# A change to a kernel

A Trainium2 kernel in raw Bass. Each change is traced through the code before it is run; then its result is given, and at the end why.

## The inputs

From the reference program:

~~~python
D_MODEL = 2048
BATCH = 1
SEQ = 128
DEPTH = 1
DEC_BATCH = 1
DEC_SEQ = 256
PAST_LEN = 128
GRID_W = 64
D_MIX = D_MODEL
D_A = D_MIX // 2
D_B = D_MIX - D_A
HEAD_A = 64
H_A = D_A // HEAD_A
CHUNK = 128
H_B = 8
HEAD_B = D_B // H_B
LORA_W = 64
LORA_A = 64
N_SHIFT = 4 * D_A + 2 * LORA_W + 2 * LORA_A
P_IN = N_SHIFT + 2 * D_B
PK_HEADS = 8
D_KEY = 256
HALF_KEY = D_KEY // 2
N_KEYS = 128
N_EXPERTS = N_KEYS * N_KEYS
TOPK = 16
TOKEN_BLOCK = 128
EPS = 1e-6
GN_EPS = 64e-5
kernel_name = "hybrid_rwkv7_chunkgmlp_peer_diffusion_step"
F32 = jnp.float32
_drawn_inputs = setup_inputs
def setup_inputs(seed: int = 0) -> dict:
    key = jax.random.key(seed)
    ks = jax.random.split(key, 40)
    nrm = lambda i, shape, s: jax.random.normal(ks[i], shape, F32) * s
    D = D_MODEL
    return {
        'x_prompt': nrm(0, (BATCH, SEQ, D), 1.0),
        'x_sample': nrm(1, (DEC_BATCH, DEC_SEQ, D), 1.0),
        'c': nrm(2, (DEC_BATCH, D), 1.0),
        'state_fwd': nrm(3, (DEC_BATCH, DEPTH, H_A, HEAD_A, HEAD_A), 0.5),
        'state_bwd': nrm(4, (DEC_BATCH, DEPTH, H_A, HEAD_A, HEAD_A), 0.5),
        'c_ctx': nrm(5, (D,), 1.0),
        'w_ada': nrm(6, (DEPTH, D, 6 * D), 0.5 * D ** -0.5),
        'b_ada': nrm(7, (DEPTH, 6 * D), 0.02),
        'g_pre1': 1.0 + nrm(8, (DEPTH, D), 0.02),
        'g_post1': 1.0 + nrm(9, (DEPTH, D), 0.02),
        'g_pre2': 1.0 + nrm(10, (DEPTH, D), 0.02),
        'g_post2': 1.0 + nrm(11, (DEPTH, D), 0.02),
        'w_in': nrm(12, (DEPTH, D, P_IN), D ** -0.5),
        'mu_shift': jax.random.uniform(ks[13], (DEPTH, N_SHIFT), F32),
        'w0': nrm(14, (DEPTH, 2, D_A), 0.5),
        'w2': nrm(15, (DEPTH, 2, LORA_W, D_A), 0.1),
        'a0': nrm(16, (DEPTH, 2, D_A), 0.3),
        'a2': nrm(17, (DEPTH, 2, LORA_A, D_A), 0.5 * LORA_A ** -0.5),
        'k_k': 0.85 + nrm(18, (DEPTH, D_A), 0.05),
        'k_a': 1.0 + nrm(19, (DEPTH, D_A), 0.05),
        'r_k': nrm(20, (DEPTH, H_A, HEAD_A), 0.1),
        'ln_x_w': 1.0 + nrm(21, (DEPTH, D_A), 0.02),
        'ln_x_b': nrm(22, (DEPTH, D_A), 0.02),
        'ln_v_w': 1.0 + nrm(23, (DEPTH, D_B), 0.02),
        'ln_v_b': nrm(24, (DEPTH, D_B), 0.02),
        'w_s': nrm(25, (DEPTH, H_B, CHUNK, CHUNK), CHUNK ** -0.5),
        'b_s': 1.0 + nrm(26, (DEPTH, H_B, CHUNK), 0.02),
        'w_out': nrm(27, (DEPTH, D_MIX, D), D_MIX ** -0.5),
        'w_query': nrm(28, (DEPTH, D, PK_HEADS * D_KEY), D ** -0.5),
        'sub_keys': nrm(29, (DEPTH, 2, PK_HEADS, N_KEYS, HALF_KEY), HALF_KEY ** -0.5),
        'expert_u': nrm(30, (DEPTH, N_EXPERTS, D), D ** -0.5),
        'expert_v': nrm(31, (DEPTH, N_EXPERTS, D), D ** -0.5),
    }
def setup_inputs(seed=0):
    import zlib
    import numpy as np
    out = dict(_drawn_inputs(seed))
    spreads = {}
    factors = {'state_fwd': 4.32,
     'state_bwd': 3.625,
     'g_post2': 8.0,
     'ln_x_w': 3.137,
     'ln_x_b': 3.403,
     'ln_v_w': 3.161,
     'ln_v_b': 3.412,
     'b_s': 3.206}
    for name, (base, spread) in spreads.items():
        noise = np.random.default_rng([zlib.crc32(name.encode()), seed]).standard_normal(out[name].shape)
        drawn = base * np.exp(spread * noise) if base else spread * noise
        out[name] = jnp.asarray(drawn.astype(out[name].dtype))
    for name, factor in factors.items():
        out[name] = (out[name] * factor).astype(out[name].dtype)
    return out
~~~

## The kernel

This version passes the check below. Parts that the changes do not touch are left out, as marked.

~~~python
from contextlib import ExitStack
import numpy as np
import concourse.bass as bass
from concourse import mybir
F32 = mybir.dt.float32
F32R = mybir.dt.float32r
U32 = mybir.dt.uint32
I32 = mybir.dt.int32
ALU = mybir.AluOpType
ACT = mybir.ActivationFunctionType
AX = mybir.AxisListType
P = 128
D = 2048
KD = D // P
CTX, LAT = 128, 256
T = CTX + LAT
TILES = T // P
GRID_W = 64
GRID_H = LAT // GRID_W
# ... lines 20 to 22 left out
PAIRS = DA // P
# ... lines 24 to 27 left out
TOPK = 16
# ... lines 29 to 71 left out
class Tally:
    def __init__(self, sem, start=0):
        self.sem, self.v = sem, start
# ... lines 75 to 84 left out
    def wait(self, n=None):
# ... lines 86 to 107 left out
def build_program(nc, x_t, c_t, cols_in, tables_in, spread_in, w_ada, w_in, w2a2, w_s, b_s, state_t, w_out, w_query,
                  keys_t, expert_u, expert_v, u_rows, y_out, state_out):
    ctx = ExitStack()
    def sem(name, start=0):
        return Tally(ctx.enter_context(nc.semaphore(name)), start)
    def sb(stack, name, shape, dt=F32):
        return stack.enter_context(nc.sbuf_tensor(name, shape, dt))
    with ctx:
        ps = ctx.enter_context(nc.psum_tensor("ps", [P, 8, 512], F32))
# ... lines 117 to 119 left out
        mod = sb(ctx, "mod", [P, 96, 2])
# ... lines 121 to 151 left out
        class Stream:
# ... lines 153 to 170 left out
            def high(self, act, it, n):
# ... lines 172 to 176 left out
                nc.scalar.activation(self.parts[n % len(self.parts)][0], self.raw[u], ACT.Copy).then_inc(hi_ready.sem, 1)
# ... lines 178 to 203 left out
            def two_drains(self, eng, parts, split, drains):
                first, both = parts[0] // RING, (parts[0] + parts[1]) // RING
                for start, end, drain in ((0, first, drains[0]), (first, both - 1, drains[1])):
                    with eng.Fori(start, end) as it:
# ... lines 208 to 231 left out
        def ada_block(pe, c, w, bank, at, first=True, last=True):
# ... lines 233 to 237 left out
        def finish_modulation(ch, a, b, sums):
            ch.link(nc.vector.tensor_tensor(
                mod[:, a:b, :], sums,
                col("b_ada", a, b - a).rearrange("p (j o) -> p j o", o=1).to_broadcast([P, b - a, 2]), ALU.add))
            for first, gain, scales in ((16, "g_pre1", True), (32, "g_post1", False), (64, "g_pre2", True), (80, "g_post2", False)):
                if a <= first < b:
                    m = mod[:, first:first + 16, :]
                    g = col(gain, 0, 16).rearrange("p (j o) -> p j o", o=1).to_broadcast([P, 16, 2])
                    if scales:
                        ch.done(nc.vector.scalar_tensor_tensor(out=m, in0=m, scalar=1.0, in1=g, op0=ALU.add, op1=ALU.mult))
# ... lines 248 to 250 left out
        class Modulate:
# ... lines 252 to 255 left out
            def vector(self, dve):
# ... lines 257 to 261 left out
                def context(k):
                    dve.wait_ge(dve_to_act.sem, dve_to_act.v + k + 1)
                    nc.vector.tensor_scalar(dst[:, k, 0:CTX], dst[:, k, 0:CTX], mod[:, self.scale_at + k, 0:1],
                                            mod[:, self.shift_at + k, 0:1], ALU.mult, ALU.add).then_inc(ctx_modulated.sem, 1)
# ... lines 266 to 274 left out
            def scalar(self, act):
                dst = self.dst
                ch = Chain(act, act_chain)
                for k in range(KD):
                    act.wait_ge(dve_to_act.sem, dve_to_act.v + k + 1)
                    ch.done(nc.scalar.activation(dst[:, k, CTX:T], dst[:, k, CTX:T], ACT.Identity,
                                                 bias=mod[:, self.shift_at + k, 1:2], scale=mod[:, self.scale_at + k, 1:2]))
                    ch.wait()
                    act.wait_ge(ctx_modulated.sem, ctx_modulated.v + k + 1)
                    nc.scalar.activation(hhi[:, k, :], dst[:, k, :], ACT.Copy).then_inc(act_to_dve.sem, 1)
# ... lines 285 to 289 left out
        with ExitStack() as s_scope, nc.Block() as block:
            row = sb(s_scope, "row", [P, RING, CTX + 2])
            grid = sb(s_scope, "grid", [P, RING, GRID_H + 2, GRID_W + 2])
            near = sb(s_scope, "near", [P, T])
            near2 = sb(s_scope, "near2", [P, LAT])
# ... lines 295 to 297 left out
            PART_ENDS = (5, 10, 14, KD)
            part_of = [sum(k >= end for end in PART_ENDS) for k in range(KD)]
# ... lines 300 to 307 left out
            n3 = near[:, CTX:T].rearrange("p (h w) -> p h w", w=GRID_W)
# ... lines 309 to 384 left out
            def _(act):
# ... lines 386 to 394 left out
                def modulate(k):
                    act.wait_ge(part_scaled.sem, part_of[k] + 1)
                    act.wait_ge(dve_to_act.sem, dve_to_act.v + k + 1)
                    ch.done(nc.scalar.activation(hf[:, k, CTX:T], hf[:, k, CTX:T], ACT.Identity,
                                                 bias=mod[:, k, 1:2], scale=mod[:, KD + k, 1:2]))
                    ch.wait()
                    act.wait_ge(ctx_modulated.sem, ctx_modulated.v + k + 1)
                    nc.scalar.activation(hhi[:, k, :], hf[:, k, :], ACT.Copy).then_inc(act_to_dve.sem, 1)
                for n in range(ADA_FRONT):
# ... lines 404 to 406 left out
                    nc.scalar.activation(ada_rows[:, n % 2, :], ps[:, 2 + n % 2, 0:P], ACT.Copy).then_inc(ada_out.sem, 1)
# ... lines 408 to 419 left out
                def drain_shift(it, u):
# ... lines 421 to 423 left out
                    nc.scalar.activation(z[:, bass.ds(j, 1), :].rearrange("p o t -> p (o t)"), ps[:, u, 0:T],
                                         ACT.Copy, scale=mu1[:, 0, bass.ds(j, 1)])
                    nc.scalar.activation(row[:, u, 1:CTX + 1], ps[:, u, 0:CTX], ACT.Copy)
                    nc.scalar.activation(grid[:, u, 1:GRID_H + 1, 1:GRID_W + 1],
                                         ps[:, u, CTX:T].rearrange("p (h w) -> p h w", w=GRID_W),
                                         ACT.Copy).then_inc(bank_free.sem, 1)
# ... lines 430 to 435 left out
            def _(dve):
# ... lines 437 to 446 left out
                ch.link(nc.vector.tensor_scalar(mu1[:, 0, :], col("mu", 0, NSHIFT), -1.0, 1.0, ALU.mult, ALU.add))
# ... lines 448 to 455 left out
                def finish(part):
                    a, end = part_of.index(part), PART_ENDS[part]
                    size = end - a
                    dve.wait_ge(ada_turned.sem, 2 * end)
                    for first in (a, KD + a):
                        m = mod[:, first:first + size, :]
                        ch.done(nc.vector.tensor_tensor(
                            m, ps[:, SUM_BANK[part], 2 * first:2 * (first + size)].rearrange("p (j s) -> p j s", s=2),
                            col("b_ada", first, size).rearrange("p (j o) -> p j o", o=1).to_broadcast([P, size, 2]), ALU.add))
                    ch.wait()
                    ch.link(nc.vector.scalar_tensor_tensor(
                        out=m, in0=m, scalar=1.0,
                        in1=col("g_pre1", a, size).rearrange("p (j o) -> p j o", o=1).to_broadcast([P, size, 2]),
                        op0=ALU.add, op1=ALU.mult))
# ... lines 470 to 474 left out
                for k in range(KD):
# ... lines 476 to 479 left out
                    nc.vector.tensor_scalar(hf[:, k, 0:CTX], hf[:, k, 0:CTX], mod[:, KD + k, 0:1],
                                            mod[:, k, 0:1], ALU.mult, ALU.add).then_inc(ctx_modulated.sem, 1)
# ... lines 482 to 487 left out
                def drain_shift(it, u):
# ... lines 489 to 494 left out
                    ch.done(nc.vector.tensor_tensor(near[:, 0:CTX], row[:, u, 0:CTX], row[:, u, 2:CTX + 2], ALU.add))
                    ch.done(nc.vector.tensor_tensor(n3, gr[:, 0:GRID_H, 1:GRID_W + 1], gr[:, 2:GRID_H + 2, 1:GRID_W + 1], ALU.add))
                    b = ch.done(nc.vector.tensor_tensor(g3, gr[:, 1:GRID_H + 1, 0:GRID_W], gr[:, 1:GRID_H + 1, 2:GRID_W + 2], ALU.add))
                    ch.wait(b)
                    ch.done(nc.vector.tensor_tensor(near[:, CTX:T], near[:, CTX:T], near2[:, :], ALU.add))
                    zc = z[:, bass.ds(j, 1), 0:CTX].rearrange("p o t -> p (o t)")
                    zl = z[:, bass.ds(j, 1), CTX:T].rearrange("p o t -> p (o t)")
                    nc.vector.scalar_tensor_tensor(out=zc, in0=near[:, 0:CTX], scalar=mu1[:, 1, bass.ds(j, 1)], in1=zc,
                                                   op0=ALU.mult, op1=ALU.add)
                    ch.wait()
                    nc.vector.scalar_tensor_tensor(out=zl, in0=near[:, CTX:T], scalar=mu1[:, 2, bass.ds(j, 1)], in1=zl,
                                                   op0=ALU.mult, op1=ALU.add).then_inc(shifted.sem, 1)
# ... lines 507 to 559 left out
        def front_factors(act, it, d):
# ... lines 561 to 563 left out
            for i, (src, sc) in enumerate(srcs):
                nc.scalar.activation(fac[d][i][:, :], src[:, :], ACT.Exp, scale=sc)
            factors.inc(nc.scalar.activation(half_next[d][:, :], tot[d][:, :], ACT.Exp, scale=-EXP_HALF))
        def front_step(dve, it, n):
            d = n // 4 if n < 8 else (n - 8) // 5
            fc = Chain(dve, front_chain, it, FRONT)
            if n < 8:
                k = n % 4
                fc.n = 7 * d + (0, 3, 4, 7)[k]
                if k == 0:
# ... lines 574 to 576 left out
                    for i in range(TILES):
                        c = slice(i * P, (i + 1) * P)
                        fc.done(nc.vector.tensor_tensor_scan(cum[:, c], table("ones"), sg[d][:, c], 0.0, ALU.mult, ALU.add))
# ... lines 580 to 590 left out
            else:
                k = (n - 8) % 5
                fc.n = 14 + 3 * d + k
                if k == 0:
                    gates.wait(dve, it, d + 3)
                    fc.done(nc.vector.tensor_scalar(kd[d][:, :], aa[d][:, :], colr("k_a", it), ka1[:, bass.ds(it, 1)], ALU.mult, ALU.add))
# ... lines 597 to 609 left out
        with ExitStack() as c_scope, nc.Block() as block:
# ... lines 611 to 618 left out
            squared, squares_sum, root_ready, inverse_ready = sem("squared"), sem("squares_sum"), sem("root_ready"), sem("inverse_ready")
# ... lines 620 to 622 left out
            tanh_done = Tally(tab_in.sem, 16)
# ... lines 624 to 633 left out
            def _(pe):
# ... lines 635 to 637 left out
                for j in range(PAIRS):
                    pe.wait_ge(squared.sem, j + 1)
                    last = pe.matmul(ps[0:16, 6, 0:T], table("heads16")[:, 16 * j:16 * j + 16], norm[:, j, :],
                                     start=(j == 0), stop=(j == PAIRS - 1))
                last.then_inc(squares_sum.sem, 1)
# ... lines 643 to 686 left out
            def _(act):
                nc.scalar.activation(z[:, Z_LW, :], z[:, Z_LW, :], ACT.Tanh).then_inc(tanh_done.sem, 1)
                for j in range(PAIRS):
                    nc.scalar.activation(norm[:, j, :], z[:, Z_K + j, :], ACT.Square, scale=col("k_k", j)).then_inc(squared.sem, 1)
# ... lines 691 to 693 left out
                act.wait_ge(squares_sum.sem, 1)
# ... lines 695 to 697 left out
                def affine(j):
# ... lines 699 to 701 left out
                    nc.scalar.activation(vn[:, j % RING, :], vz[:, j, :], ACT.Identity, bias=col("ln_v_b", j), scale=col("ln_v_w", j)
                                         ).then_inc(vn_ready.sem, 1)
                def copy(j):
# ... lines 705 to 707 left out
                    nc.scalar.activation(vt[:, j % RING, :], ps[:, 2 + j % RING, 0:T], ACT.Copy).then_inc(vt_ready.sem, 1)
# ... lines 709 to 719 left out
            def _(dve):
                ch = Chain(dve, dve_chain)
                ch.done(nc.vector.tensor_scalar(ka1[:, :], col("k_a", 0, PAIRS), -1.0, 1.0, ALU.mult, ALU.add))
# ... lines 723 to 732 left out
                def scale(j):
# ... lines 734 to 738 left out
                def add_bias(j):
                    dve.wait_ge(mixed.sem, j + 1)
                    nc.vector.tensor_tensor(biased[:, j % RING, :].rearrange("p (c t) -> p c t", c=TILES),
                                            ps[:, 4 + j % RING, 0:T].rearrange("p (c t) -> p c t", c=TILES),
                                            bsp[:, j:j + 1, :].to_broadcast([P, TILES, P]), ALU.add).then_inc(bias_added.sem, 1)
# ... lines 744 to 746 left out
                scale(0)
                scale(1)
# ... lines 749 to 752 left out
                for j in range(HB):
                    if j + 2 < HB:
                        scale(j + 2)
# ... lines 756 to 761 left out
            squared.v += PAIRS
            squares_sum.v += 1
# ... lines 764 to 773 left out
        with ExitStack() as d_scope, nc.Block() as block:
# ... lines 775 to 867 left out
            def _(pool):
# ... lines 869 to 874 left out
                for it in range(PAIRS):
                    v_copied.inc(nc.gpsimd.tensor_copy(vs[:, :], zb(Z_V, it)))
                    ch = Chain(pool, pool_chain, it, 2)
                    for g in range(2):
# ... lines 879 to 883 left out
                        init_ready.inc(nc.gpsimd.tensor_tensor(tt[:, g], tt[:, g], e, ALU.add))
# ... lines 885 to 891 left out
                    nc.gpsimd.tensor_scalar(zb(Z_K, it), zb(Z_K, it), colr("ln_x_b", it), None, ALU.add)
                ch.close(PAIRS)
            @block.scalar
            def _(act):
                def ada_copy(it, late):
                    act.wait_ge(ada_used.sem, ADA_FRONT + PER_PAIR * it + (PER_PAIR if late else ADA_EARLY))
                    act.wait_ge(ada_turned.sem, ADA_FRONT + 2 * it + late)
                    nc.scalar.activation(ada_row[:, :], ps[:, 7 if late else 3, 0:P], ACT.Copy).then_inc(ada_out.sem, 1)
                def ada_sums(it, late):
# ... lines 901 to 903 left out
                    nc.scalar.activation(mod[:, a:a + n, :], ps[:, bank, at:at + 2 * n].rearrange("p (j s) -> p j s", s=2),
                                         ACT.Copy).then_inc(ada_kept.sem, 1)
                def keep_factors(it):
                    for d in range(2):
                        toks.wait(act, it, 2 + d)
                        toks_ready.inc(nc.scalar.activation(btok[d][:, :, :, :].rearrange("p a b c -> p (a b c)"),
                                                            ps[:, 1 + d, :], ACT.Copy))
                def keep_values(it):
                    toks.wait(act, it, 1)
                    toks_ready.inc(nc.scalar.activation(vtok[:, :], ps[:, 0, 0:T], ACT.Copy))
                def one(it, more):
                    ada_copy(it, 0)
                    for g in range(GR):
# ... lines 917 to 919 left out
                        tn_ready.inc(nc.scalar.activation(tn[:, g], tiled(ps[:, INIT_BANK[g], 0:T]), ACT.Copy))
# ... lines 921 to 924 left out
                    for n in range(NL * GR):
# ... lines 926 to 929 left out
                        tt_ready.inc(nc.scalar.activation(late(whole(tt, g), g, b), dense(ps[:, 4 + g % 2, 0:TILES * HEAD], b), ACT.Copy))
# ... lines 931 to 936 left out
                    for turn, w in ((0, 2), (2, 1)):
                        n = 0 if turn == 0 else 1
                        for d in range(2):
                            rhs_in.wait(act, it, 2 * n + d + 1)
                            rhs_ready.inc(nc.scalar.activation(rs[d][:, 0:w], ps[:, 0 + d, 0:P * w].rearrange("p (a h v) -> p a h v", a=w, h=2), ACT.Copy))
                        if turn == 0:
                            ada_sums(it, 1)
                        for d in range(2):
                            solved.wait(act, it, 2 * n + d + 1)
                            solved_ready.inc(nc.scalar.activation(sa_[d][:, turn:turn + w],
                                                                  ps[:, 2 + d, 0:P * w].rearrange("p (a h v) -> p a h v", a=w, h=2), ACT.Copy))
# ... lines 948 to 952 left out
                    nc.scalar.activation(zb(Z_R, it), ps[:, 5, 0:T], ACT.Copy).then_inc(y_copied.sem, 1)
# ... lines 954 to 962 left out
            def _(dve):
                def operands_of(it):
# ... lines 965 to 977 left out
                    ch.link(nc.vector.tensor_tensor(kd[0][:, :], kd[0][:, :], kd[1][:, :], ALU.add))
# ... lines 979 to 981 left out
                def one(it, more, behind):
# ... lines 983 to 991 left out
                    for g in (2, 3):
                        scores_masked.wait(dve, it, 9 + g)
                        ch.link(nc.vector.tensor_tensor(tt[:, g], G[:, g, :, 0, :], scan_tables("two1").to_broadcast([P, TILES, P]), ALU.mult))
                        init_ready_dve.inc(nc.vector.tensor_tensor(
                            tt[:, g], tt[:, g], table("ident").rearrange("p (o t) -> p o t", o=1).to_broadcast([P, TILES, P]), ALU.add))
# ... lines 997 to 1009 left out
                    for lv, b in enumerate(LEVELS):
# ... lines 1011 to 1019 left out
                        for g in range(GR):
# ... lines 1021 to 1023 left out
                            tadds.inc(nc.vector.tensor_tensor(t, dense(ps[:, 2 + g % 2, 0:TILES * HEAD], b), t, ALU.add))
# ... lines 1025 to 1031 left out
                    for d in range(2):
# ... lines 1033 to 1038 left out
                        ch.link(nc.vector.tensor_tensor(stm[d][:, :], ps[:, 6 + d, P:2 * P], s0[d][:, 0, :], ALU.add))
# ... lines 1040 to 1243 left out
        def stack_right(stack, name, shape, dt=F32):
            return stack.enter_context(nc.sbuf_tensor(name, shape, dt, side="right"))
        def add_to_residual(branch, squares):
# ... lines 1247 to 1250 left out
            with nc.Block() as block:
                @block.vector
                def _(dve):
                    ch = Chain(dve, dve_chain)
                    scaled = {}
                    def scale(k):
                        scaled[k] = ch.done(nc.vector.tensor_tensor(branch[:, k, :], branch[:, k, :], rstd[:, :], ALU.mult))
                    for k in range(SCALED):
                        scale(k)
                    for k in range(KD):
                        if k + SCALED < KD:
                            scale(k + SCALED)
                        ch.wait(scaled[k])
                        ch.done(nc.vector.tensor_tensor(x[:, k, :], branch[:, k, :], x[:, k, :], ALU.add))
# ... lines 1265 to 1296 left out
        def query_high(act, n):
            act.wait_ge(w_landed[n].sem, 16)
            nc.scalar.activation(whi[:, n], raw[:, n], ACT.Copy).then_inc(w_high.sem, 1)
# ... lines 1300 to 1304 left out
        with ExitStack() as n_scope, nc.Block() as block:
# ... lines 1306 to 1310 left out
            out_gates, squared_out = Tally(v_scaled.sem, HB), Tally(vn_ready.sem, HB)
# ... lines 1312 to 1326 left out
            def _(pe):
                for j in range(PAIRS):
                    pe.matmul(ps[:, j, 0:T], table("head_mean"), z[:, j, :], start=True, stop=True).then_inc(gn_mean.sem, 1)
                for j in range(PAIRS):
                    pe.wait_ge(squared.sem, squared.v + j + 1)
                    last = pe.matmul(ps[0:16, 0, 0:T], table("heads16")[:, 16 * j:16 * j + 16], z[:, Z_V + j, :],
                                     start=(j == 0), stop=(j == PAIRS - 1))
                last.then_inc(squares_sum.sem, 1)
# ... lines 1335 to 1365 left out
            def _(act):
                for j in range(PAIRS):
                    act.wait_ge(gn_dev.sem, j + 1)
                    nc.scalar.activation(z[:, Z_V + j, :], z[:, j, :], ACT.Square).then_inc(squared.sem, 1)
                act.wait_ge(squares_sum.sem, squares_sum.v + 1)
                nc.scalar.activation(inv[:, :], ps[0:16, 0, 0:T], ACT.Sqrt, bias=eps[0:16, 1:2], scale=1.0 / HEAD
                                     ).then_inc(root_ready.sem, 1)
                nc.scalar.activation(hhi[:, PAIRS:KD, :], z[:, Z_U:Z_U + HB, :], ACT.Copy).then_inc(y_high.sem, 1)
                for n in range(RING):
                    st.high(act, 0, n)
                for j in range(PAIRS):
                    act.wait_ge(y_ready.sem, j + 1)
                    nc.scalar.activation(hhi[:, j, :], z[:, j, :], ACT.Copy).then_inc(y_high.sem, 1)
# ... lines 1379 to 1383 left out
                def gated_out(it, u):
                    o = flat(z[:, bass.ds(it * RING + u + OUT_AT, 1), :])
                    nc.scalar.activation(o[:, 0:CTX], ps[:, u, 0:CTX], ACT.Copy,
                                         scale=mod[:, bass.ds(it * RING + u + 32, 1), 0:1].rearrange("p o s -> p (o s)"))
                    nc.scalar.activation(o[:, CTX:T], ps[:, u, CTX:T], ACT.Copy,
                                         scale=mod[:, bass.ds(it * RING + u + 32, 1), 1:2].rearrange("p o s -> p (o s)")
# ... lines 1390 to 1404 left out
            def _(dve):
# ... lines 1406 to 1413 left out
                def scale(j):
                    dve.wait_ge(inverse_spread.sem, inverse_spread.v + j + 1)
                    nc.vector.tensor_tensor(z[:, j, :], z[:, j, :], ps[:, 4 + j % 4, 0:T], ALU.mult).then_inc(heads_scaled.sem, 1)
                def add(j):
                    dve.wait_ge(heads_scaled.sem, heads_scaled.v + j + 1)
                    nc.vector.scalar_tensor_tensor(out=z[:, j, :], in0=z[:, j, :], scalar=col("ln_x_w", j), in1=z[:, Z_K + j, :],
                                                   op0=ALU.mult, op1=ALU.add).then_inc(y_summed.sem, 1)
# ... lines 1421 to 1423 left out
                scale(0)
                for j in range(PAIRS):
                    if j + 1 < PAIRS:
                        scale(j + 1)
                    add(j)
# ... lines 1429 to 1438 left out
                finish_modulation(ch, ADA_FRONT, 96, mod[:, ADA_FRONT:96, :])
                dve.sem_inc(out_gates.sem, 1)
                ch.close()
                def add_square(it, u):
                    dve.wait_ge(squared_out.sem, it * RING + squared_out.v + u + 1)
                    dve.wait_ge(sq_added.sem, it * RING + u + 1)
                    nc.vector.tensor_tensor(square_sum, square_sum, flat(z[:, bass.ds(it * RING + u + Z_U, 1), :]), ALU.add
# ... lines 1446 to 1470 left out
        SETS = LAT // GT
# ... lines 1472 to 1483 left out
        gate_table = nc.dram_tensor("gate_table", [P, NK + PAD, LAT], F32, kind="Internal").ap()
        act_table = nc.dram_tensor("act_table", [P, NK + PAD, LAT], F32, kind="Internal").ap()
# ... lines 1486 to 1491 left out
        slot = halves_at[:, 0:3 * LAT].rearrange("p (a t) -> p a t", a=3)
        htok = sb(ctx, "htok", [P, D])
        act_f = sb(ctx, "act_f", [P, 2, LAT])
# ... lines 1495 to 1519 left out
        def in_bank(a, n, dt=F32):
            part = pick_bank[:, a:a + n]
            part = part if dt == F32 else part.bitcast(dt)
            return part.rearrange("p (s t k) -> p s t k", s=n // ONE, t=TILES)
# ... lines 1524 to 1534 left out
        gate_in = carve(fb_, 2, 2, LAT)
        act_in = carve(fb_, 2, 2, LAT)
        accs = carve(fb_, D)
        vg = [carve(fb_, D) for _ in range(4)]
# ... lines 1539 to 1541 left out
        act_hi, act_lo = [h[:, 0:8, 0:CTX].rearrange("p (r e h) t -> p r e h t", r=2, e=2) for h in (hhi, hlo)]
# ... lines 1543 to 1545 left out
        keys_landed, x_saved, x_back = sem("keys_in"), sem("x_saved"), sem("x_back")
# ... lines 1547 to 1554 left out
        fa_mask, fb_mask, fa_act = sem("fa_mask"), sem("fb_mask"), sem("fa_act")
        table_done, staged = sem("table_done"), sem("staged")
        stage_out = [sem("stage_out0"), sem("stage_out1")]
        ug_landed, ug_used = [sem(f"ug_landed{r}") for r in range(UG)], sem("ug_used")
        vg_landed, vg_used = [sem(f"vg_landed{r}") for r in range(4)], sem("vg_used")
        v_landed = [sem(f"v_landed{r}") for r in range(4)]
        gate_landed = [sem("gate_landed0"), sem("gate_landed1")]
        gated_, act_high, act_split = sem("act_gated"), sem("act_high"), sem("act_split")
        weights_in, weights_ready = sem("weights_in"), sem("weights_ready")
# ... lines 1564 to 1569 stand in the diff
        front_high = Tally(root_ready.sem, 2)
        front_low = [Tally(inverse_ready.sem, 2), Tally(heads_scaled.sem, 2 * PAIRS)]
        FRONT_K = KD // 2
        def raw_at(m):
            return m % 3
        def landings(m):
            return 16 * (m // 3 + 1)
        def low_of(eng, ops, m):
            r = m % 2
            part = slice(0, KD)
            if m < M_SCAT:
                part = slice(FRONT_K, KD)
# ... lines 1582 to 1585 left out
            ops.tensor_tensor(wlo[:, r, part], u_raw[raw_at(m)][:, part], whi[:, r, part].bitcast(F32), ALU.subtract
                              ).then_inc(w_low[r].sem, 1)
        def high_of(act, m):
            r = m % 2
            part = slice(0, KD)
            act.wait_ge(w_landed[raw_at(m)].sem, landings(m))
            act.wait_ge(prod.sem, m - 1)
            if m < M_SCAT:
                part = slice(FRONT_K, KD)
                nc.scalar.activation(whi[:, r, 0:FRONT_K], u_raw[raw_at(m)][:, 0:FRONT_K], ACT.Copy).then_inc(front_high.sem, 1)
            nc.scalar.activation(whi[:, r, part], u_raw[raw_at(m)][:, part], ACT.Copy).then_inc(w_high.sem, 1)
# ... lines 1597 to 1600 left out
        def up_product(pe, m, bank):
            r = m % 2
            for k in range(KD):
                if k == FRONT_K:
                    rest_of_low(pe, m)
                moving_hi, moving_lo = hhi[:, k, CTX:T], hlo[:, k, CTX:T]
# ... lines 1607 to 1610 left out
        def wide_product(pe, r, bank):
            both = bank.rearrange("p (s t) -> p s t", s=2)
            for k in range(KD):
                pe.matmul(both, whi[:, r, k, :], hboth[:, :, k, CTX:T], start=(k == 0), stop=False)
                last = pe.matmul(both[:, 0], wlo[:, r, k, :], hhi[:, k, CTX:T], start=False, stop=(k == KD - 1))
# ... lines 1616 to 1619 left out
        with nc.Block() as block:
            @block.sync
            def _(sp):
# ... lines 1623 to 1677 left out
                    for n in range(4):
                        if n % 2 == 0:
                            j = n // 2
                            sp.wait_ge(act_split.sem, it * 2 + (j + 1))
                            groups(j, it * 4 + (2 * j + 4))
                        sp.wait_ge(w_low[n % 2].sem, it * 2 + (M_DOWN // 2 + 1 + n // 2))
                        load_v(expert_v[bass.ds(it * 4 + (4 + n), 1)].rearrange("o i d -> (o i) d"), n)
                with sp.Fori(0, NK // 4 - 1) as it:
                    down(it)
# ... lines 1687 to 1696 stand in the diff
                    act.wait_ge(prod.sem, m + 1)
                    if g >= 2:
                        act.wait_ge(spilled[g % 2].sem, 16 * (g // 2))
                    nc.scalar.activation(act_f[:, g % 2], ps[:, 2 + g % 2, 0:LAT], ACT.Gelu_apprx_tanh).then_inc(u_out.sem, 1)
                def keep_half(it, n):
                    act.wait_ge(prod.sem, it * TURN_OF + (M_SCAT + n + 1))
                    if isinstance(it, int) and n == 0:
                        act.wait_ge(gates_done.sem, 1)
                    else:
                        act.wait_ge(up_summed.sem, it * TURN_OF + (up_summed.v + n))
                    nc.scalar.activation(up_half, ps[:, 2 + n % 2, LAT:2 * LAT], ACT.Copy).then_inc(up_halved.sem, 1)
# ... lines 1708 to 1712 left out
                for h in range(PKH):
                    m = h * PER_HEAD
                    for n in range(2):
                        act.wait_ge(prod.sem, m + n + 1)
                        nc.scalar.activation(qs[:, n, :], ps[:, n, 0:T], ACT.Copy).then_inc(q_out.sem, 1)
                        if h or n:
                            high_of(act, m + n + 2)
                    if h == 0:
                        for j in range(4):
                            act.wait_ge(ht_turned.sem, j + 1)
                            nc.scalar.activation(htok[:, j * 512:(j + 1) * 512], ps[:, (6, 3)[j % 2], :], ACT.Copy
# ... lines 1724 to 1726 left out
                    for n in range(2):
# ... lines 1728 to 1730 left out
                        nc.scalar.activation(score[:, n, :, :].rearrange("p t k -> p (t k)"), ps[:, 4 + n, 0:T], ACT.Copy
# ... lines 1732 to 1734 left out
                def gate_quad(q):
                    act.wait_ge(fa_mask.sem, q + 1)
                    for t in range(4):
                        f = fa[:, (4 * q) % 8 + t, :]
                        nc.scalar.activation(f, f, ACT.Copy, scale=slot[:, 0, 4 * q + t:4 * q + t + 1]).then_inc(fa_act.sem, 1)
                def copies(q):
# ... lines 1741 to 1744 left out
                    nc.scalar.activation(stage[:, s % 2, :, t0:t0 + 4],
                                         ps[:, (0, 1, 4, 5)[q % 4], :].rearrange("p (t i) -> p i t", t=4),
                                         ACT.Copy).then_inc(staged.sem, 1)
# ... lines 1748 to 1750 left out
                for n in range(UPRE):
# ... lines 1752 to 1756 left out
                    if n == UPRE - 2:
                        act.wait_ge(slots_turned.sem, 1)
                        nc.scalar.activation(slot[:, :, :], ps[:, 4:7, 0:LAT], ACT.Copy).then_inc(slots_here.sem, 1)
# ... lines 1760 to 1777 left out
                def rest(it, n):
# ... lines 1779 to 1786 left out
                    nc.scalar.activation(whi[:, r], source, ACT.Copy).then_inc(w_high.sem, 1)
# ... lines 1788 to 1796 left out
                for n in range(REST - TURNS * TURN_OF):
                    rest(TURNS, n)
                    spill_own(NK - 4 + n)
                    if n == 2:
                        act.wait_ge(gated_.sem, 1)
                        nc.scalar.activation(act_hi[:, 0], by_tile(act_in[:, 0]), ACT.Copy).then_inc(act_high.sem, 1)
# ... lines 1803 to 1805 left out
                def period(it, j, more=True):
                    if more:
# ... lines 1808 to 1810 left out
                        nc.scalar.activation(act_hi[:, (j + 1) % 2], by_tile(act_in[:, (j + 1) % 2]), ACT.Copy).then_inc(act_high.sem, 1)
                        for e in range(2):
# ... lines 1813 to 1815 left out
                            nc.scalar.activation(whi[:, e], v_raw[r], ACT.Copy).then_inc(w_high.sem, 1)
# ... lines 1817 to 1828 left out
                def root(n, ready):
                    act.wait_ge(scale_ready.sem, ready)
                    nc.scalar.activation(tok_sum[:, n:n + 1], tok_sum[:, n:n + 1], ACT.Sqrt, bias=eps[:, 0:1], scale=1.0 / D
                                         ).then_inc(squares_done.sem, 1)
                def evict(tile, ready):
                    act.wait_ge(scale_ready.sem, ready)
                    for c in range(4):
                        nc.scalar.activation(done_tok[:, tile, c * 512:(c + 1) * 512], ps[:, 4 * tile + c, :], ACT.Copy,
                                             scale=tok_sum[:, 1 + tile:2 + tile]).then_inc(evicted.sem, 1)
                sum_squares(0)
                root(1, 1)
                evict(0, 2)
                root(0, 3)
# ... lines 1842 to 1847 stand in the diff
                    for k in range(KD):
                        pe.wait_ge(dve_to_pe.sem, dve_to_pe.v + k + 1)
                        for r in range(2):
                            if k == 0:
                                pe.wait_ge(w_low[r].sem, 1)
                            bank = ps[:, r, 0:T]
                            pe.matmul(bank, whi[:, r, k, :], hhi[:, k, :], start=(k == 0), stop=False)
                            pe.matmul(bank, whi[:, r, k, :], hlo[:, k, :], start=False, stop=False)
                            last = pe.matmul(bank, wlo[:, r, k, :], hhi[:, k, :], start=False, stop=(k == KD - 1))
# ... lines 1857 to 1870 left out
                def up(m, g):
# ... lines 1872 to 1876 left out
                    up_product(pe, m, ps[:, 2 + g % 2, 0:LAT])
                def turn_tokens(j):
                    if j >= 2:
                        pe.wait_ge(ht_out.sem, j - 1)
                    for i in range(4):
                        last = pe.transpose(ps[:, (6, 3)[j % 2], i * P:(i + 1) * P], h2[:, 4 * j + i, 0:CTX], table("ident"))
# ... lines 1883 to 1906 left out
                for n in range(UPRE):
                    up(M_PRE + n, U_PRE + n)
                    if n == UPRE - 2:
# ... lines 1910 to 1912 left out
                        for part, src in enumerate((gates, first, second)):
                            for tile in range(2):
                                last = pe.transpose(ps[:, 4 + part, tile * P:(tile + 1) * P], src[:, 1 + tile, :], table("ident"))
# ... lines 1916 to 1948 left out
                def down(it, b, first=False, last=False):
# ... lines 1950 to 1954 left out
                    for tile in range(2):
                        ah, al = [t[:, b // 2, r, tile, :] for t in (act_hi, act_lo)]
                        for c in range(4):
                            bank, part = ps[:, 4 * tile + c, :], slice(c * 512, (c + 1) * 512)
# ... lines 1959 to 1962 left out
                            pe.matmul(bank, ah, vh[:, part], start=first, stop=False)
                            done = pe.matmul(bank, ah, vl[:, part], start=False, stop=False)
                            done = pe.matmul(bank, al, vh[:, part], start=False, stop=last)
# ... lines 1966 to 1979 left out
                for g in range(4):
# ... lines 1981 to 1984 left out
                    last.then_inc(turned_back.sem, 1)
                pe.wait_ge(evicted.sem, 8)
                for j in range(KD // 2):
                    if j >= 4:
                        pe.wait_ge(added_back.sem, j - 3)
# ... lines 1990 to 1994 left out
                    last.then_inc(turned_back.sem, 1)
            @block.gpsimd
            def _(pool):
# ... lines 1998 to 2011 left out
                        for n in range(2):
                            gather_u(2 * (h - 1) + n)
                pool.wait_ge(idx_ready.sem, 2)
                for s in range(EARLY_DOTS, SLOTS):
                    gather_u(s)
                pool.wait_ge(stage_out[0].sem, 16 * (SETS // 2))
                pool.wait_ge(stage_out[1].sem, 16 * (SETS // 2))
                for s in range(SLOTS):
# ... lines 2020 to 2025 stand in the diff
                    def settle():
                        ch.wait()
                        dve.sem_inc(settled.sem, 1)
                    n = len(srcs)
                    settle()
                    for i in range(n):
                        ch.done(nc.vector.max(values[i][:, 0:8], srcs[i]))
                    settle()
# ... lines 2034 to 2044 left out
                def choose(h, ch):
# ... lines 2046 to 2052 left out
                    for tile in range(TILES):
                        ch.done(nc.vector.tensor_tensor(
                            cand[:, tile], best1[:, tile, :].rearrange("p (a o) -> p a o", o=1).to_broadcast([P, TOPK, TOPK]),
                            best2[:, tile:tile + 1, :].to_broadcast([P, TOPK, TOPK]), ALU.add))
# ... lines 2057 to 2070 left out
                    for s in range(2):
                        for tile in range(TILES):
                            part = onehot[:, s, tile * TOPK:(tile + 1) * TOPK, :]
                            ch.done(nc.vector.tensor_tensor(
                                part, part, whichf[:, s, tile:tile + 1, :].to_broadcast([P, TOPK, TOPK]), ALU.mult))
                    ch.wait()
                    for s, dst in enumerate((first, second)):
                        ch.done(nc.vector.tensor_reduce(dst[:, :, at], onehot[:, s].rearrange("p (t k) j -> p t k j", t=TILES),
                                                        AX.X, ALU.add))
                    ch.wait()
                def indices(ch, at):
# ... lines 2082 to 2084 left out
                    ch.link(nc.vector.tensor_tensor(summed, scaled, first[:, 0, at], ALU.add))
# ... lines 2086 to 2117 left out
                ch.link(nc.vector.tensor_reduce(total, g16, AX.X, ALU.add))
# ... lines 2119 to 2134 left out
                def add_halves(it, n):
# ... lines 2136 to 2139 left out
                    nc.vector.tensor_tensor(act_f[:, r], ps[:, 2 + r, 0:LAT], up_half, ALU.add
# ... lines 2141 to 2190 left out
                def weigh(it, n, first=False):
                    dve.wait_ge(vg_landed[n].sem, it * 16 + 16)
                    if first:
                        nc.vector.tensor_scalar(accs[:, :], vg[n], dots[:, 0:1], None, ALU.mult).then_inc(vg_used.sem, 1)
                        return
                    dve.wait_ge(vg_used.sem, it * 4 + n)
                    nc.vector.scalar_tensor_tensor(out=accs[:, :], in0=vg[n], scalar=dots[:, bass.ds(it * 4 + n, 1)], in1=accs[:, :],
                                                   op0=ALU.mult, op1=ALU.add).then_inc(vg_used.sem, 1)
# ... lines 2199 to 2221 left out
                def reduced(tile, done):
                    dve.wait_ge(squares_done.sem, done)
                    nc.vector.tensor_reduce(tok_sum[:, 1 + tile:2 + tile], tok_part[:, tile, :], AX.X, ALU.add).then_inc(scale_ready.sem, 1)
# ... lines 2225 to 2230 left out
                nc.vector.scalar_tensor_tensor(out=vg[0], in0=accs[:, :], scalar=1.0, in1=accs[:, :], op0=ALU.mult, op1=ALU.mult,
# ... lines 2232 to 2235 left out
                reduced(1, 4)
                inverted(2, 5)
                dve.wait_ge(x_back.sem, 16)
                for g in range(4):
                    dve.wait_ge(turned_back.sem, g + 1)
                    for i in range(4):
                        k = 4 * g + i
                        part = x[:, k, 0:CTX]
# ... lines 2244 to 2250 stand in the diff
                        part = x[:, k, CTX:T]
                        last = nc.vector.scalar_tensor_tensor(out=part, in0=ps[:, (4 + j) % 8, i * LAT:(i + 1) * LAT],
                                                              scalar=mod[:, 80 + k, 1:2], in1=part, op0=ALU.mult, op1=ALU.add)
                    last.then_inc(added_back.sem, 1)
        w_scope.close()
        h_scope.close()
def lay_out(i):
    def chan(a):
        return np.ascontiguousarray(np.asarray(a).reshape(-1, P).T)
    def blocks(w):
        w = np.asarray(w)
        return np.ascontiguousarray(w.reshape(KD, P, -1, P).transpose(2, 1, 0, 3))
    g = {k: np.asarray(v) for k, v in i.items()}
    xs = np.concatenate([g["x_prompt"][0], g["x_sample"][0]], 0)
    cc = np.stack([g["c_ctx"], g["c"][0]], 0)
# ... lines 2266 to 2290 left out
OUTS = {"y_out": ((P, KD, T), "float32"), "state_out": ((PAIRS, P, 2, HEAD), "float32")}
def kernel(**inputs):
# ... lines 2293 to 2302 left out
    y = np.asarray(got["y_out"]).transpose(2, 1, 0).reshape(T, D)
    st = np.asarray(got["state_out"]).reshape(PAIRS, 2, HEAD, 2, HEAD).transpose(3, 0, 1, 4, 2)
    st = st.reshape(2, 1, 1, 2 * PAIRS, HEAD, HEAD)
    return (np.ascontiguousarray(y[None, :CTX]), np.ascontiguousarray(y[None, CTX:]),
            np.ascontiguousarray(st[0]), np.ascontiguousarray(st[1]))
~~~

## The check

Each version is built for the chip and then run in the instruction-level simulator with its race detector on. The run must end, and the outputs must be finite and agree with the reference within bounds. A version can fail by a data race, a semaphore race, a deadlock, NaN or inf, wrong values, a read of memory that it has not written, or a refusal by the build. The simulator fills memory that was never written with NaN and refuses most reads of bytes that still belong to an earlier tile. The race detector takes semaphore waits and drains, with what follows from them, as order. Queue order serves between TensorE's matmuls and transposes, except in the row-tile case below; on another engine it does not order a compute instruction's write after an earlier compute instruction's read, whatever the distance. It also counts as data races, when nothing orders them, two engines on one PSUM bank and 32-partition quadrant, reads included; two matmuls from different row tiles of one tiling mode into one bank and quadrant; and two Pool instructions in which different Q7 cores both read or both write the same 16 partitions, the cores being counted from each operand's start partition. A wait on an engine's compute instruction covers its earlier compute instructions. Most reads of SBUF or PSUM bytes last written under another tensor's name are refused, padding included.

## Change 1, to the kernel above

~~~diff
--- before.py
+++ after.py
@@ -1564,6 +1564,9 @@
         sums_ready, squares_done, scale_ready = sem("sums_ready"), sem("squares_done"), sem("scale_ready")
         evicted, turned_back, added_back = sem("evicted"), sem("turned_back"), sem("added_back")
         stores_y = sem("stores_y")
+        odd_scaled, odd_added = Tally(squares_sum.sem, 2), Tally(squared.sem, 2 * PAIRS)
+        odd = vg[2].rearrange("p (j t) -> p j t", t=LAT)
+        Y_PARTS = ((0, 4), (4, 8), (8, 12), (12, 14), (14, 16))
         up_half = rstd[:, 0:LAT]
         up_summed, up_halved = Tally(vt_ready.sem, HB), Tally(mixed.sem, HB)
         ctx_scaled = Tally(vn_turned.sem, HB)
@@ -1687,10 +1690,11 @@
                 sp.wait_ge(ug_used.sem, SLOTS)
                 sp.wait_ge(x_saved.sem, 16)
                 sp.dma_start(x[:, :, :], x_kept).then_inc(x_back.sem, 16)
-                for k in range(0, KD, 4):
-                    sp.wait_ge(added_back.sem, 4 + 2 * (k // 4 + 1))
-                    sp.dma_start(y_out[:, k:k + 4, :], x[:, k:k + 4, :]).then_inc(stores_y.sem, 16)
-                sp.wait_ge(stores_y.sem, 16 * (KD // 4))
+                for k, end in Y_PARTS:
+                    sp.wait_ge(added_back.sem, 4 + (end + 2) // 4)
+                    sp.wait_ge(odd_added.sem, odd_added.v + 2 * (end // 4))
+                    sp.dma_start(y_out[:, k:end, :], x[:, k:end, :]).then_inc(stores_y.sem, 16)
+                sp.wait_ge(stores_y.sem, 16 * len(Y_PARTS))
             @block.scalar
             def _(act):
                 def gelu(m, g):
@@ -1842,6 +1846,11 @@
                 sum_squares(1)
                 root(2, 5)
                 evict(1, 6)
+                for j in range(1, KD // 2, 2):
+                    act.wait_ge(turned_back.sem, 4 + j + 1)
+                    for i in range(2):
+                        nc.scalar.activation(odd[:, j - 1 + i, :], ps[:, (4 + j) % 8, i * LAT:(i + 1) * LAT], ACT.Copy,
+                                             scale=mod[:, 80 + 2 * j + i, 1:2]).then_inc(odd_scaled.sem, 1)
             @block.tensor
             def _(pe):
                 def first_queries():
@@ -2020,6 +2029,12 @@
                     if s >= 4:
                         pool.wait_ge(vg_used.sem, s - 3)
                     gather(v_rows, s, vg[s % 4], vg_landed[s % 4])
+                pool.wait_ge(x_back.sem, 16)
+                for j in range(1, KD // 2, 2):
+                    for i in range(2):
+                        pool.wait_ge(odd_scaled.sem, odd_scaled.v + j + i)
+                        part = x[:, 2 * j + i, CTX:T]
+                        nc.gpsimd.tensor_tensor(part, odd[:, j - 1 + i, :], part, ALU.add).then_inc(odd_added.sem, 1)
             @block.vector
             def _(dve):
                 def best16(ch, srcs, spares, values, indices):
@@ -2244,7 +2259,7 @@
                         last = nc.vector.scalar_tensor_tensor(out=part, in0=ps[:, g, i * P:(i + 1) * P], scalar=mod[:, 80 + k, 0:1],
                                                               in1=part, op0=ALU.mult, op1=ALU.add)
                     last.then_inc(added_back.sem, 1)
-                for j in range(KD // 2):
+                for j in range(0, KD // 2, 2):
                     dve.wait_ge(turned_back.sem, 4 + j + 1)
                     for i in range(2):
                         k = 2 * j + i
~~~

### Trace

1. Hunks in order.
 - Setup: adds `odd_scaled = Tally(squares_sum.sem, 2)`, `odd_added = Tally(squared.sem, 2 * PAIRS)`, the view `odd` over `vg[2]`, and `Y_PARTS`.
 - Sync: four stores of `x` become five, gated by `added_back` and `odd_added`; final wait is 16 * 5.
 - Scalar: after `evict(1, 6)`, eight Copies with scale from PSUM banks (4+j)%8, j odd, into `odd`.
 - GpSimd: after the gathers, a wait on `x_back`, then eight `tensor_tensor` adds into `x[:, 2*j+i, CTX:T]`.
 - Vector: the latent loop keeps even j only, so four increments of `added_back` go away.

2. Semaphore bases. `squares_sum` gets one increment from `last.then_inc(squares_sum.sem, 1)` in the c block (followed by `squares_sum.v += 1`) and one in the n block, whose reader waits for `squares_sum.v + 1`. That makes 2, the given start. `squared` gets PAIRS in the c block and PAIRS in the n block (`squared.v + j + 1`), with PAIRS = 1024/128 = 8, so 16 = 2 * PAIRS. Could another reuse of either semaphore shift the base? None is printed; some lines are left out. The earlier waits sit in earlier blocks, so the new increments cannot meet them. `sem` enters its semaphores in `ctx`, so both remain alive.

3. View shape. `vg[2]` is `carve(fb_, D)`, 2048 fp32 per partition; "p (j t) -> p j t" with t = 256 gives 8 slots. Index j-1+i: j=1 gives 0,1; j=3 gives 2,3; j=5 gives 4,5; j=7 gives 6,7. All eight are distinct and in bounds. No space is added.

4. Scalar against GpSimd counts. Each Copy increments `odd_scaled`, two per odd j. GpSimd waits for v + j + i: j=1 gives 3 and 4 (one and two Copies done); j=5 gives 7 and 8 (the fifth and sixth); j=7 gives 9 and 10 (the seventh and eighth). Each wait equals exactly the Copy that writes the slot read. Closed.

5. Sync counts. `added_back` has 4 context increments, then one per even j.
 - end=4: waits for 5 (j=0, k 0,1) and odd 2 (j=1, k 2,3). Good.
 - end=8: 6 (j=2, k 4,5) and odd 4 (k 6,7).
 - end=12: 14//4=3, so 7 (j=4, k 8,9) and odd 6 (k 10,11).
 - end=14: 16//4=4, so 8 (j=6, k 12,13) and odd 2*3=6; k 12,13 are both even j, so nothing more is needed.
 - end=16: 18//4=4, so 8, and odd 8 (k 14,15).
 Totals reached are 8 and 8, so no wait is beyond reach. The context columns of all k are covered by `added_back` above 4. The stores total five times 16 = 80, matching `16 * len(Y_PARTS)`.

6. Does the tensor engine still get its `added_back` counts after four of them vanish? It waits only `if j >= 4: pe.wait_ge(added_back.sem, j - 3)`, values 1 to 4, all produced by the context groups g = 0..3. No cycle arises.

7. PSUM banks. Odd j use banks 5, 7, 1, 3; even j use 4, 6, 0, 2. Scalar waits `turned_back >= 4 + j + 1`: 6, 8, 10, 12, with total 4 + 8 = 12. Bank 5 was read by `evict(1, 6)`; PE waits `evicted >= 8` before rewriting. Bank 1 was read by Vector for context group 1; PE waits `added_back >= 2` before j=5 writes it, and Scalar reads after that. No later j writes a bank being read: j=4..7 use 0..3 and j=0..3 use 4..7. The Trainium skill's PSUM page says two engines on one bank and quadrant collide, reads included; Scalar and Vector are on different banks or ordered through PE. Closed.

8. Legality. ScalarE reads PSUM and writes SBUF in fp32; Copy with a [P,1] `mod` scale already occurs in `gated_out`. Index 80 + 2j + i reaches 95, inside 96, column 1 for the latents, the same scalar Vector used. The GpSimd operands are `odd` and `x`, both SBUF, so the ban on PSUM is kept. All operands cover partitions from 0, so each Q7 core handles its own 16 partitions in every instruction; successive adds touch different columns.

9. Overwriting `vg[2]`. Who used it last? Gather s = 126 writes it and Vector waits `vg_landed[2]` before `weigh` reads it. Is the Scalar write ordered after that read? Scalar waits `turned_back >= 6`, a PE increment that follows `pe.wait_ge(evicted.sem, 8)`. The last evictions wait `scale_ready >= 6`. The printed Vector tail, after the weighing, has the `accs` square into `vg[0]`, `reduced(1, 4)` and `inverted(2, 5)`, which feed these counts. A wait on a Vector instruction covers earlier ones, so the weighing is behind it. The context transposes also have to follow the finished `accs`. If Scalar's own `sum_squares` used this part as scratch, its completion is covered through `evicted` and PE.

10. Could `done_tok`, read by PE for later j while Scalar fills `odd`, share bytes with `vg[2]`? Its carving line is left out. The printed lines show only `vg` after `accs` in `fb_`. This stays a residual risk with no printed support.

11. GpSimd and `x`. It waits `x_back >= 16`, the full count of the restoring DMA, before reading or writing `x`. Vector writes `x[:, k, 0:CTX]` for all k and `CTX:T` for even j; GpSimd writes `CTX:T` for odd j. These are disjoint. Does the wait block something GpSimd owes? All gathers are issued before it, and the restore waits on `ug_used` and `x_saved`, not on the later adds. No cycle appears.

12. Reads and names. `odd` is written by Scalar before GpSimd reads it under the same tensor name; every one of the 256 columns of each slot is written. `x` was restored under its own name.

13. Values. The odd chunks compute ps * scale, then + x, the same expression that Vector computed; any difference is rounding only. The transposes are unchanged.

14. Weighing. Counts, banks and ranges agree. The riskiest access is Scalar's write into `vg[2]`, closed by `act.wait_ge(turned_back.sem, 4 + j + 1)` behind PE's `evicted` wait. Left over are the unseen placement of `done_tok` and any unseen use of the two recycled semaphores. The forecast is a pass.

Verdict before the run: it passes the check (chance of passing: 86 in 100).

### Result

The version passed the check. It also gave the right result on a Trainium2 chip.

## Why change 1 passed

A near version failed with a data race:

~~~text
PsumBankConflict: PSUM bank conflict (core 0): Activation READ(ps) and the earlier DVE READ(ps) both use PSUM bank 4, partitions 0-31, and nothing orders them: the earlier instruction is DVE instruction #2755 and engine Activation is only synchronized with DVE instructions through #2738.
[cut]
~~~

From that version to this one (the hunks that bear on the fault; 2 others are left out):

~~~diff
--- before.py
+++ after.py
@@ -1847,8 +1847,9 @@
                 root(2, 5)
                 evict(1, 6)
-                for j in range(KD // 2):
+                for j in range(1, KD // 2, 2):
                     act.wait_ge(turned_back.sem, 4 + j + 1)
-                    nc.scalar.activation(odd[:, j, :], ps[:, (4 + j) % 8, LAT:2 * LAT], ACT.Copy, scale=mod[:, 80 + 2 * j + 1, 1:2]
-                                         ).then_inc(odd_scaled.sem, 1)
+                    for i in range(2):
+                        nc.scalar.activation(odd[:, j - 1 + i, :], ps[:, (4 + j) % 8, i * LAT:(i + 1) * LAT], ACT.Copy,
+                                             scale=mod[:, 80 + 2 * j + i, 1:2]).then_inc(odd_scaled.sem, 1)
             @block.tensor
             def _(pe):
@@ -2258,9 +2260,12 @@
                                                               in1=part, op0=ALU.mult, op1=ALU.add)
                     last.then_inc(added_back.sem, 1)
-                for j in range(KD // 2):
+                for j in range(0, KD // 2, 2):
                     dve.wait_ge(turned_back.sem, 4 + j + 1)
-                    part = x[:, 2 * j, CTX:T]
-                    nc.vector.scalar_tensor_tensor(out=part, in0=ps[:, (4 + j) % 8, 0:LAT], scalar=mod[:, 80 + 2 * j, 1:2],
-                                                   in1=part, op0=ALU.mult, op1=ALU.add).then_inc(added_back.sem, 1)
+                    for i in range(2):
+                        k = 2 * j + i
+                        part = x[:, k, CTX:T]
+                        last = nc.vector.scalar_tensor_tensor(out=part, in0=ps[:, (4 + j) % 8, i * LAT:(i + 1) * LAT],
+                                                              scalar=mod[:, 80 + k, 1:2], in1=part, op0=ALU.mult, op1=ALU.add)
+                    last.then_inc(added_back.sem, 1)
         w_scope.close()
         h_scope.close()
~~~

The place most easily broken is PSUM sharing in the latent tail, because Scalar and Vector now both drain banks there. The PSUM skill page states that two engines on one bank and quadrant collide, reads included, and the check counts the same.

In this version `for j in range(1, KD // 2, 2)` gives Scalar banks 5, 7, 1, 3. `for j in range(0, KD // 2, 2)` gives Vector banks 4, 6, 0, 2. Both halves of a bank go to one engine. Vector's earlier context reads of banks 1 and 3 are ordered by PE's `pe.wait_ge(added_back.sem, j - 3)` (2 for j=5, 4 for j=7), then by Scalar's wait on `turned_back`.

The near version split each bank by columns: Vector read `ps[:, (4 + j) % 8, 0:LAT]` and Scalar read `LAT:2 * LAT`. Both waited only for the same `turned_back` count, so nothing ordered the two reads. The message names Activation READ and DVE READ on bank 4. The likely pair is j=0, since (4+0)%8 is 4; the message does not quote the lines. Before the change, Vector alone drained these latent banks.

This version also gave the right result on the chip. The near version on a chip is not run.

The trace in hindsight. The forecast was right, and step 7 decided it: it listed the odd and even banks, applied the rule that reads collide too, and ordered the context reads through PE. The slot, wait and store counts in steps 3 to 5 recount correctly. Step 9 rests partly on left-out lines: the calls of `weigh`, the wait before the context transposes, and a guess about `sum_squares`. Step 10 left open where `done_tok` lies, and step 2 left open an unseen reuse of the two semaphores. The pass with the race detector on settles these doubts for the checker.

To carry over. When the draining of PSUM banks is split between ScalarE and VectorE, list the bank each engine reads on every trip, and check that no bank and 32-partition quadrant is read by both unless a wait orders them; disjoint columns of one bank do not help.
